# A change to a kernel

A Trainium2 kernel in Tile. Each change is traced through the code before it is run; then its result is given, and at the end why.

## The inputs

From the reference program:

~~~python
D_MODEL = 1024
BATCH = 1
SEQ = 256
DEPTH = 1
D_FF = 2816
A_HEADS = 8
A_HEAD_DIM = 64
A_WIDTH = A_HEADS * A_HEAD_DIM
MOBA_BLOCK = 256
MOBA_TOPK = 3
Q_CHUNK = 64
G_GROUPS = 8
G_CHUNK = 128
G_WIDTH = 512
G_GROUP_DIM = G_WIDTH // G_GROUPS
IN_WIDTH = 3 * A_WIDTH + 2 * G_WIDTH
N_BRANCHES = 2
EPS = 1e-6
kernel_name = "hybrid_moba_gmlp_macaron_block"
_drawn_inputs = setup_inputs
def setup_inputs(seed: int = 0) -> dict:
    key = jax.random.key(seed)
    ks = jax.random.split(key, 24)
    L, D = DEPTH, D_MODEL
    def w(k, shape, fan_in, mult=1.0):
        return jax.random.normal(k, shape, jnp.float32) * (mult * fan_in ** -0.5)
    def gain(k, shape):
        return 1.0 + 0.05 * jax.random.normal(k, shape, jnp.float32)
    def bias(k, shape, s=0.02):
        return s * jax.random.normal(k, shape, jnp.float32)
    return {
        "x": jax.random.normal(ks[0], (BATCH, SEQ, D), jnp.float32),
        "ffn1_norm": gain(ks[1], (L, D)),
        "ffn1_w_gate": w(ks[2], (L, D, D_FF), D),
        "ffn1_w_up": w(ks[3], (L, D, D_FF), D),
        "ffn1_w_down": w(ks[4], (L, D_FF, D), D_FF),
        "mix_norm": gain(ks[5], (L, D)),
        "w_in": w(ks[6], (L, D, IN_WIDTH), D),
        "gmlp_ln_g": gain(ks[7], (L, G_WIDTH)),
        "gmlp_ln_b": bias(ks[8], (L, G_WIDTH)),
        "gmlp_w_s": w(ks[9], (L, G_GROUPS, G_CHUNK, G_CHUNK), G_CHUNK, 0.5),
        "gmlp_b_s": 1.0 + bias(ks[10], (L, G_GROUPS, G_CHUNK), 0.05),
        "w_branch_attn": w(ks[11], (L, A_WIDTH, D), A_WIDTH),
        "w_branch_gmlp": w(ks[12], (L, G_WIDTH, D), G_WIDTH),
        "w_gate": w(ks[13], (L, D, N_BRANCHES * D), D),
        "b_gate": bias(ks[14], (L, N_BRANCHES * D)),
        "w_out": w(ks[15], (L, D, D), D),
        "ffn2_norm": gain(ks[16], (L, D)),
        "ffn2_w_gate": w(ks[17], (L, D, D_FF), D),
        "ffn2_w_up": w(ks[18], (L, D, D_FF), D),
        "ffn2_w_down": w(ks[19], (L, D_FF, D), D_FF),
        "final_norm": gain(ks[20], (D,)),
    }
def setup_inputs(seed=0):
    import zlib
    import numpy as np
    out = dict(_drawn_inputs(seed))
    spreads = {}
    factors = {'gmlp_ln_g': 8.0,
     'gmlp_ln_b': 34.678,
     'gmlp_b_s': 3.592,
     'b_gate': 8.0,
     'ffn2_norm': 3.061}
    for name, (base, spread) in spreads.items():
        noise = np.random.default_rng([zlib.crc32(name.encode()), seed]).standard_normal(out[name].shape)
        drawn = base * np.exp(spread * noise) if base else spread * noise
        out[name] = __import__('jax').numpy.asarray(drawn.astype(out[name].dtype))
    for name, factor in factors.items():
        out[name] = (out[name] * factor).astype(out[name].dtype)
    return out
~~~

## The kernel

This version passes the check below. Parts that the changes do not touch are left out, as marked.

~~~python
from contextlib import ExitStack
import numpy as np
import concourse.bass as bass
import concourse.tile as tile
from concourse import mybir
from concourse._compat import with_exitstack
from concourse.masks import make_identity
F32 = mybir.dt.float32
F32R = mybir.dt.float32r
BF16 = mybir.dt.bfloat16
AF = mybir.ActivationFunctionType
ALU = mybir.AluOpType
AX = mybir.AxisListType
PSUM = bass.MemoryType.PSUM
P = 128
D = 1024
S = 256
NT = S // P
DFF = 2816
KB = D // P
FB = DFF // P
HEADS = 8
HD = 64
AW = HEADS * HD
GG = 8
GW = 512
EPS = 1e-6
UC = 256
CH = 256
NC = DFF // CH
FIRST = 2
RING = 5
RAW = 7
DEEP = RING - 1
ALONE = RING - 2
PAIRED = RING - 3
SEVEN = (0, 2, 4, 6)
REST = [k for k in range(FB) if k // 2 not in SEVEN]
PLAIN = len(REST) // 2
WARM = 17
@with_exitstack
def block_kernel(ctx, tc, t, out):
    nc = tc.nc
    consts = ctx.enter_context(tc.tile_pool(name="consts", bufs=1))
    rawp = ctx.enter_context(tc.tile_pool(name="rawp", bufs=RAW))
    sump = ctx.enter_context(tc.tile_pool(name="sump", bufs=2))
    wp = ctx.enter_context(tc.tile_pool(name="wp", bufs=RING))
    act = ctx.enter_context(tc.tile_pool(name="act", bufs=1))
    tmp = ctx.enter_context(tc.tile_pool(name="tmp", bufs=2))
    small = ctx.enter_context(tc.tile_pool(name="small", bufs=4))
    psum = ctx.enter_context(tc.tile_pool(name="psum", bufs=8, space=PSUM))
    dram = ctx.enter_context(tc.tile_pool(name="dram", bufs=1, space=bass.MemoryType.DRAM))
    def bank(name):
        return psum.tile([P, 512], F32, tag="ps", name=name)
    def by_32(x):
        return x.rearrange("p (q t) -> p q t", t=32)
    def h_block(c):
        return h[:, c // 4, :, c % 4 * 32:(c % 4 + 1) * 32]
    ROW = S + 2 * CH
    front = act.tile([P, 2 * FB * S], F32, tag="aT", name="front")
    def load_front(queue, k, end, c0=0, c1=ROW):
        a, b = KB * (k + c0 > 0) + k * ROW + c0, KB + (end - 1) * ROW + c1
        queue.dma_start(front[:, a:b], t["first"][:, a:b])
    load_front(nc.sync, 0, 1, 0, S + CH)
    load_front(nc.scalar, 0, 1, S + CH, ROW)
    load_front(nc.sync, 1, 2)
    ident = consts.tile([P, P], F32, name="ident")
    make_identity(nc, ident)
    nhalf = consts.tile([P, 1], F32, name="nhalf")
    nc.vector.memset(nhalf, -0.5)
    eps = consts.tile([P, 1], F32, name="eps")
    nc.vector.memset(eps, EPS)
    ones = consts.tile([P, P], F32R, name="ones")
    nc.scalar.activation(ones, ident, AF.Identity, scale=0.0, bias=1.0)
    warm = small.tile([P, 1], F32, tag="warm", name="warm", bufs=1)
    nc.scalar.activation(warm, nhalf, AF.Silu)
    zeros = act.tile([P, S], BF16, tag="ws", name="zeros")
    nc.vector.memset(zeros, 0.0)
    wps = bank("warm")
    for i in range(WARM):
        nc.tensor.matmul(wps[:, :S], zeros[:, :P], zeros, start=True, stop=True)
    units = []
    def add_units(name, n):
        first = len(units)
        units.extend((name, i) for i in range(n))
        return first
    f1 = add_units("f1", 2 * NC)
    f1d = []
    for n in range(PLAIN):
        if n < len(SEVEN):
            f1d.append((len(units), n))
            units.extend([("f1s", n, "single"), ("f1s", n, "sums")])
        f1d.append((len(units), None))
        units.append(("f1d", n))
    mq, mk, mgv = (len(units) + i for i in range(3))
    units.extend((name, i) for i in range(2) for name in ("q", "k", "gv"))
    mu, mv = (add_units(name, 2) for name in ("u", "v"))
    mg = add_units("gate", 8)
    mb = len(units)
    units.extend([("bg", 0), ("ba", 0), ("bg", 1), ("ba", 1)])
    mo = add_units("out", 4)
    f2 = add_units("f2", 2 * NC)
    f2d = []
    for i in range(FB // 2):
        f2d.append(len(units))
        units.extend([("f2d", i, "single"), ("f2d", i, "sums")] if i in SEVEN else [("f2d", i)])
    def kind(i):
        return units[i][2] if len(units[i]) > 2 else None
    parts, raws = {}, {}
    fetched, done_to = [2 * FIRST], [2 * FIRST]
    hold = [None]
    def unit_tile(i):
        a, b = t[units[i][0]].shape[2:]
        shape = {"single": [P, 3, 2, 512], "sums": [P, 4, 2, 512]}.get(kind(i), [P, a, 2, b])
        parts[i] = wp.tile(shape, F32R, tag="w", name=f"w{i}")
    def half(i, hf):
        a = t[units[i][0]].shape[2]
        return slice(hf * a // 2, (hf + 1) * a // 2)
    def fetch_to(n):
        while fetched[0] < min(n, hold[0] or n, 2 * len(units)):
            i, hf = divmod(fetched[0], 2)
            fetched[0] += 1
            if kind(i) == "sums":
                continue
            name, u = units[i][:2]
            _, p, a, b = t[name].shape
            raws[i, hf] = rawp.tile([P, a // 2, b], F32, tag="raw", name=f"raw{i}_{hf}")
            nc.sync.dma_start(raws[i, hf], t[name][u][:, half(i, hf), :])
    def split_half(later=False):
        i, hf = divmod(done_to[0], 2)
        if hf == 0:
            unit_tile(i)
        fetch_to(done_to[0] + RAW)
        done_to[0] += 1
        if kind(i):
            return quarters(i, hf)
        w, sl = parts[i], half(i, hf)
        return split(w[:, sl, 0, :], w[:, sl, 1, :], raws.pop((i, hf)), later)
    def quarters(i, hf):
        w = parts[i]
        if kind(i) == "single":
            r = raws[i, hf].rearrange("p one (n c) -> p (one n) c", c=512)
            r, to = (r, w[:, 1:3]) if hf else (r[:, :1], w[:, :1])
        else:
            if hf == 0:
                (a, b), (c, d) = ([r[:, 0, n:n + 512] for n in (0, 512)] for r in [raws.pop((i - 1, k)) for k in range(2)])
                for k in range(2):
                    raws[i, k] = sump.tile([P, 2, 512], F32, tag="sum", name=f"sum{i}_{k}")
                first, second = raws[i, 0], raws[i, 1]
                nc.vector.tensor_add(first[:, 0], a, b)
                nc.vector.tensor_add(first[:, 1], b, d)
                nc.vector.tensor_add(second[:, 0], first[:, 0], d)
                nc.vector.tensor_add(second[:, 1], second[:, 0], c)
            r, to = raws.pop((i, hf)), w[:, 2 * hf:2 * hf + 2]
        return split(to[:, :, 0, :], to[:, :, 1, :], r)
    def split_to(n):
        while done_to[0] < 2 * min(n, len(units)):
            split_half()
        fetch_to(done_to[0] + RAW)
    def unit(i, ahead=PAIRED):
        split_to(i + 1 + ahead)
        return parts[i]
    def mm_high(ps, st, both, first, last):
        nc.tensor.matmul(ps, st, both.rearrange("p two n -> p (two n)"), start=first, stop=last)
    def mm_low(ps, st, both):
        n = both.shape[-1]
        nc.tensor.matmul(ps[:, n:], st, both[:, 0, :], start=False, stop=False)
    def by_passes(sides, ks=range(KB), K=KB):
        for k in ks:
            if k < K - 1:
                for ps, of in sides:
                    (sh, _), both = of(k)
                    mm_high(ps, sh, both, k == 0, False)
        for k in ks:
            for ps, of in sides:
                (_, sl), both = of(k)
                mm_low(ps, sl, both)
        if K - 1 in ks:
            for ps, of in sides:
                (sh, _), both = of(K - 1)
                mm_high(ps, sh, both, False, True)
    def mm3(ps, st, mv_, first, last):
        (sh, sl), (mh, ml) = st, mv_
        nc.tensor.matmul(ps, sh, mh, start=first, stop=False)
        nc.tensor.matmul(ps, sh, ml, start=False, stop=False)
        nc.tensor.matmul(ps, sl, mh, start=False, stop=last)
    def split(hi, lo, src, later=False):
        nc.scalar.copy(hi, src)
        def rest():
            nc.vector.tensor_sub(lo, src, hi.bitcast(F32))
        return rest if later else rest()
    def alloc_T(name, tags):
        return [act.tile([P, 4, 2, S], F32R, tag=tag, name=f"{name}{c}") for c, tag in enumerate(tags)]
    def both_of(nT, k):
        return nT[k // 4][:, k % 4]
    def block_of(nT, k):
        return both_of(nT, k)[:, 0, :], both_of(nT, k)[:, 1, :]
    def in_order():
        return tc.manual_schedule(engines={mybir.EngineType.DVE, mybir.EngineType.Activation})
    squares = {}
    def square(two, pair, name, tag=None):
        if pair == 0:
            squares[name] = act.tile([P, KB, S], F32, tag=tag, name=f"sq{name}")
        to = squares[name][:, 2 * pair:2 * pair + 2, :]
        if len(two.shape) == 4:
            to = to.rearrange("p b (q t) -> p b q t", t=32)
        nc.scalar.activation(to, two, AF.Square, scale=D ** -0.5)
    def token_sums(name, engine=nc.vector):
        sq = squares[name]
        for n in (4, 2, 1):
            engine.tensor_add(sq[:, :n, :], sq[:, :n, :], sq[:, n:2 * n, :])
    def sum_parts(name):
        sq = squares[name]
        squares[name] = tmp.tile([P, 2, S], F32R, tag="hg", name=f"sqp{name}")
        split(squares[name][:, 0, :], squares[name][:, 1, :], sq[:, 0, :])
    def token_factors(name):
        ps = bank(f"sums{name}")
        nc.tensor.matmul(ps, ones, squares.pop(name).rearrange("p two n -> p (two n)"), start=True, stop=True)
        ms = small.tile([P, NT], F32, tag="ms", name=f"ms{name}")
        for j in range(NT):
            so_far = EPS
            for q in range(2):
                own = tmp.tile([P, P], BF16, tag="own", name=f"own{name}{j}{q}", bufs=1)
                to = ms[:, j:j + 1] if q else small.tile([P, 1], F32, tag="ms1", name=f"ms1{name}{j}")
                nc.vector.tensor_tensor_reduce(own, ps[:, q * S + j * P:q * S + (j + 1) * P], ident, 1.0, so_far,
                                               op0=ALU.mult, op1=ALU.add, accum_out=to)
                so_far = to
        r = small.tile([P, NT], F32, tag="rstd", name=f"rstd{name}")
        nc.gpsimd.tensor_tensor(r, ms, nhalf.to_broadcast([P, NT]), op=ALU.pow)
        return [r[:, j:j + 1] for j in range(NT)]
    HALVES = ((0, 512), (512, 512))
    def high_part(nT, c, gain):
        nc.scalar.activation(by_32(block_of(nT, c)[0]), h_block(c), AF.Identity, scale=gain[:, c:c + 1])
    def low_part(nT, c, gain):
        hi, low = block_of(nT, c)
        nc.vector.scalar_tensor_tensor(by_32(low), h_block(c), gain[:, c:c + 1], by_32(hi).bitcast(F32),
                                       op0=ALU.mult, op1=ALU.subtract)
    def down_features(i0, n_units, both_of_k, scale, gain, nT, name, free, near, behind):
        acc = [bank(f"acc{name}{c}") for c in range(KB)]
        K = 2 * n_units
        def blocks(cs, ks):
            def of(c):
                def at(k):
                    w, sl = parts[i0 + k // 2], slice(c * P, (c + 1) * P)
                    return (w[:, k % 2, 0, sl], w[:, k % 2, 1, sl]), both_of_k(k)
                return at
            by_passes([(acc[c], of(c)) for c in cs], ks, K)
        far = n_units - near
        for i in range(far):
            unit(i0 + i, ALONE if i == far - 1 else PAIRED)
            for cs in ((range(4), range(4, 6), range(6, KB)) if i == 0 else (range(KB),)):
                blocks(cs, (2 * i, 2 * i + 1))
            for then in behind[i:i + 1]:
                then()
        lows = []
        for c in range(KB):
            blocks([c], range(2 * far, K))
            for q in range(2):
                nc.vector.scalar_tensor_tensor(h_block(c), by_32(acc[c][:, q * S:(q + 1) * S]), scale, h_block(c),
                                               op0=ALU.mult, op1=ALU.add)
            high_part(nT, c, gain)
            if c:
                low_part(nT, c - 1, gain)
            if c in (4, KB - 1):
                lows.append(split_half(True))
            if c % 2:
                pair = h[:, c // 4, :, (c - 1) % 4 * 32:(c % 4 + 1) * 32]
                square(pair.rearrange("p q (b t) -> p b q t", t=32), c // 2, name, free)
        low_part(nT, KB - 1, gain)
        for rest in lows:
            rest()
        token_sums(name)
        sum_parts(name)
    def product(banks, name, key, st, w, last):
        first = key not in banks
        if first:
            banks[key] = bank(f"acc{name}" + "_".join(map(str, key)))
        mm3(banks[key], st, w, first, last)
    def seven(name, at, i, tokens_of, acc, shared, ahead=DEEP):
        a, b, d = tokens_of(2 * i, 0), tokens_of(2 * i + 1, 0), tokens_of(2 * i + 1, 1)
        last = i == SEVEN[-1]
        def of(w, n):
            return w[:, n, 0, :], w[:, n, 1, :]
        def form(n):
            return tuple(hidden.forms[i][:, n, two, :] for two in range(2))
        w = unit(at, ahead)
        product(shared, name, (1,), a, of(w, 0), last)
        product(acc, name, (0, 0), b, of(w, 1), False)
        product(acc, name, (0, 512), form(3), of(w, 2), False)
        w = unit(at + 1, ahead)
        product(shared, name, (5,), form(0), of(w, 0), last)
        product(shared, name, (7,), form(1), of(w, 1), last)
        product(shared, name, (6,), form(2), of(w, 2), last)
        product(acc, name, (1, 0), d, of(w, 3), False)
    def settle_seven(name, shared, scale, hh):
        p1, p5, p6, p7 = (shared[n,] for n in (1, 5, 6, 7))
        both = sump.tile([P, 2, 512], F32, tag="sum", name=f"both{name}")
        m, u = both[:, 0], both[:, 1]
        def add(x, by, j, c0):
            to = hh[:, j, c0:c0 + 512]
            nc.vector.scalar_tensor_tensor(to, x, by, to, op0=ALU.mult, op1=ALU.add)
        nc.scalar.copy(u, p1)
        add(p1, scale, 0, 0)
        nc.vector.tensor_add(u, p6, u)
        nc.vector.tensor_add(m, p7, u)
        add(m, scale, 1, 0)
        def rest():
            nc.vector.tensor_add(u, p5, u)
            add(u, -scale, 0, 512)
            nc.vector.tensor_add(m, p5, m)
            add(m, -scale, 1, 512)
        return rest
    def down(at, part_of, scale, hh, name, done, cuts, behind):
        acc, shared = {}, {}
        K = 2 * len(at)
        near = K - 4
        def add(ps, j, c0, n):
            sl = slice(c0, c0 + n)
            nc.vector.scalar_tensor_tensor(hh[:, j, sl], ps, scale, hh[:, j, sl], op0=ALU.mult, op1=ALU.add)
        def tokens_of(k, j):
            return tuple(p[:, j * P:(j + 1) * P] for p in part_of(k))
        def ends(j, c0, k):
            return k == (K - 1 if (c0, 512) in cuts[j] else near - 1)
        for i in range(len(at) - 2):
            if i in SEVEN:
                seven(name, at[i], i, tokens_of, acc, shared)
                if i == SEVEN[-1]:
                    settle_seven(name, shared, scale, hh)()
            else:
                w = unit(at[i], DEEP)
                for kk in range(2):
                    for j in range(NT):
                        for c0, n in HALVES:
                            product(acc, name, (j, c0), tokens_of(2 * i + kk, j),
                                    tuple(w[:, kk, two, c0:c0 + n] for two in range(2)), ends(j, c0, 2 * i + kk))
            for then in behind[i:i + 1]:
                then()
        for j in range(NT):
            for c0, n in HALVES:
                if (c0, n) not in cuts[j]:
                    add(acc[j, c0], j, c0, n)
        for j in range(NT):
            for hf, (c0, n) in enumerate(cuts[j]):
                whole = (c0, n) in HALVES
                ps = acc[j, c0] if whole else bank(f"end{name}{j}{c0}")[:, :n]
                for i in range(len(at) - 2, len(at)):
                    for kk in range(2):
                        k = 2 * i + kk
                        w = unit(at[i])
                        mm3(ps, tokens_of(k, j), tuple(w[:, kk, two, c0:c0 + n] for two in range(2)),
                            not whole and k == near, k == K - 1)
                add(ps, j, c0, n)
                done(hh, j, hf)
    def chunk(i0, nT, name, c, us=range(2), ps=None, apart=1, ahead=ALONE):
        if ps is None:
            ps = [bank(f"{name}_{c}{j}") for j in range(NT)]
        for u in us:
            w = unit(i0 + 2 * c + apart * u, ahead)
            for k in range(4):
                for j in range(NT):
                    st = tuple(p[:, j * P:(j + 1) * P] for p in block_of(nT, 4 * u + k))
                    mm3(ps[j], st, (w[:, k, 0, :], w[:, k, 1, :]), u + k == 0, u == 1 and k == 3)
        return ps
    def from_way(to, way):
        squares32 = way.rearrange("(q r) a n -> r q a n", r=32)
        for a in range(4):
            nc.sync.dma_start(to[32 * a:32 * a + 32], squares32[:, :, a, :])
    def by_token(way):
        return way.rearrange("(j p) a n -> p j (a n)", p=P)
    def settle_in(to, back):
        to = to.rearrange("p k two (q c) -> p two q k c", c=32)
        split(to[:, 0], to[:, 1], back.rearrange("p q (k c) -> p q k c", c=32))
    class Hidden:
        def __init__(self, name):
            self.name = name
            self.aT = act.tile([P, FB, 2, S], F32R, tag="aT", name=f"{name}h")
            self.turned, self.way, self.back, self.forms = {}, {}, {}, {}
        def glu(self, c, ps, rs):
            self.turned[c] = tmp.tile([P, NT, CH], F32, tag="hg", name=f"{self.name}t{c}")
            for j in range(NT):
                sg = tmp.tile([P, CH], F32, tag="s", name=f"{self.name}s{c}{j}")
                nc.scalar.activation(sg, ps[j][:, :CH], AF.Silu, scale=rs[j])
                a = tmp.tile([P, CH], F32, tag="a", name=f"{self.name}a{c}{j}")
                nc.vector.scalar_tensor_tensor(a, ps[j][:, CH:], rs[j], sg, op0=ALU.mult, op1=ALU.mult)
                nc.vector.transpose(self.turned[c][:, j, :], a)
        def blocks(self, p):
            return min(4, FB - 4 * p)
        def leave(self, c):
            p, e = divmod(c, 2)
            n = 32 * self.blocks(p)
            if e == 0:
                self.way[p] = dram.tile([S, 4, n], F32, name=f"{self.name}way{p}")
            nc.sync.dma_start(by_token(self.way[p])[:, :, CH * e:CH * (e + 1)], self.turned.pop(c))
        def arrive(self, p):
            n = 32 * self.blocks(p)
            beside = dict(tag="back", bufs=1) if n == P else dict(tag="hg")
            self.back[p] = tmp.tile([P, S // 32, n], F32, name=f"{self.name}back{p}", **beside)
            from_way(self.back[p], self.way.pop(p))
        def form_behind(self, c, tags):
            p, odd = divmod(c - 4, 2)
            for i in SEVEN if p >= 0 and not odd else ():
                if i // 2 == p:
                    n = SEVEN.index(i)
                    if n % 2 == 0:
                        self.two = act.tile([P, 2, 4, 2, P], F32R, tag=tags[n // 2], name=f"{self.name}forms{n}")
                    self.form(p, i % 2, self.two[:, n % 2])
        def form(self, p, e, to):
            def of(j, k):
                return self.back[p][:, 4 * j:4 * j + 4, 64 * e + 32 * k:64 * e + 32 * (k + 1)]
            f = tmp.tile([P, 4, P], F32, tag="form", name=f"{self.name}form{p}{e}", bufs=1)
            of_f = [f[:, n].rearrange("p (q c) -> p q c", c=32) for n in range(4)]
            nc.vector.tensor_sub(of_f[0], of(1, 1), of(1, 0))
            nc.vector.tensor_sub(of_f[1], of(0, 0), of(1, 0))
            nc.vector.scalar_tensor_tensor(of_f[2], of_f[0], -1.0, of(0, 0), op0=ALU.mult, op1=ALU.subtract)
            nc.vector.tensor_add(of_f[3], of_f[2], of(0, 1))
            split(to[:, :, 0, :], to[:, :, 1, :], f)
            self.forms[2 * p + e] = to
        def settle(self, p):
            settle_in(self.aT[:, 4 * p:4 * p + self.blocks(p)], self.back.pop(p))
        def move(self, c):
            if c:
                self.leave(c - 1)
            if c > 2:
                (self.arrive if c % 2 else self.settle)((c - 3) // 2)
        def rest(self):
            last = NC // 2
            def first():
                self.leave(NC - 1)
                self.arrive(last - 1)
                self.arrive(last)
            return [first, lambda: self.settle(last - 1), lambda: self.settle(last)]
    nT = alloc_T("n1", ("nA", "nB"))
    def inputs_of(rows):
        return rows.rearrange("p (k c) -> p k c", k=KB)[:, :, :S]
    for i in range(FIRST):
        unit_tile(i)
    for k in range(KB):
        if k > 1:
            load_front(nc.sync, k, k + 1)
        row = front[:, KB + k * ROW:KB + (k + 1) * ROW]
        x, w, g = row[:, :S], row[:, S:], front[:, k:k + 1]
        x_hi, x_lo = block_of(nT, k)
        hi, lo = (parts[k // 4][:, k % 4, q, :] for q in range(2))
        def x_high():
            nc.scalar.activation(x_hi, x, AF.Identity, scale=g)
        def x_low():
            nc.vector.scalar_tensor_tensor(x_lo, x, g, x_hi.bitcast(F32), op0=ALU.mult, op1=ALU.subtract)
        with in_order():
            x_high()
            if k == 0:
                nc.vector.tensor_copy(hi[:, :CH], w[:, :CH])
                nc.scalar.copy(hi[:, CH:], w[:, CH:])
            else:
                nc.scalar.copy(hi, w)
            x_low()
            for c in (slice(0, CH), slice(CH, 2 * CH)) if k == 0 else (slice(0, 2 * CH),):
                nc.vector.tensor_sub(lo[:, c], w[:, c], hi[:, c].bitcast(F32))
    fetch_to(2 * FIRST + 6)
    sums = [[bank(f"f1_0{j}") for j in range(NT)]]
    for k in range(KB):
        hi, lo = (parts[k // 4][:, k % 4, q, :] for q in range(2))
        st = [tuple(p[:, j * P:(j + 1) * P] for p in block_of(nT, k)) for j in range(NT)]
        for c in (slice(0, CH), slice(CH, 2 * CH)) if k == 0 else (slice(0, 2 * CH),):
            for j in range(NT):
                nc.tensor.matmul(sums[0][j][:, c], st[j][0], hi[:, c], start=k + c.start == 0, stop=False)
        for j in range(NT):
            nc.tensor.matmul(sums[0][j], st[j][1], hi, start=False, stop=False)
        for j in range(NT):
            nc.tensor.matmul(sums[0][j], st[j][0], lo, start=False, stop=k == KB - 1)
    with in_order():
        x = inputs_of(front[:, KB:KB + KB * ROW])
# ... lines 472 to 477 left out
        sum_parts("1")
        sums.append(chunk(f1, nT, "f1", 1))
        rs = token_factors("1")
        sums.append(chunk(f1, nT, "f1", 2))
        hidden = Hidden("f1")
        for c in range(2):
            hidden.glu(c, sums[c], rs)
    ht1 = act.tile([P, NT, D], F32, tag="nD", name="ht1")
    for j in range(NT):
        nc.sync.dma_start(ht1[:, j, :], t["by_tokens"][j * P:(j + 1) * P, :])
    for c in range(2, NC):
        if c > 2:
            sums.append(chunk(f1, nT, "f1", c, ahead=DEEP))
            hidden.form_behind(c, ("h", "nC"))
            for moved in (1, 2, 3) if c == 3 else (c,):
                hidden.move(moved)
        hidden.glu(c, sums[c], rs)
    cols = consts.tile([P, 2 * KB + GG], F32, name="cols")
    nc.sync.dma_start(cols, t["cols"])
    gain2, gain3, bs = cols[:, :KB], cols[:, KB:2 * KB], cols[:, 2 * KB:]
    wsT = act.tile([P, GG, P], F32, tag="ws", name="wsT")
    nc.sync.dma_start(wsT, t["w_sT"])
    nc.gpsimd.affine_select(out=wsT, in_=wsT, compare_op=ALU.is_ge, fill=0.0, base=0,
                            pattern=[[0, GG], [1, P]], channel_multiplier=-1)
    mask = consts.tile([P, P], F32, name="mask")
    nc.gpsimd.memset(mask, 0.0)
    nc.gpsimd.affine_select(out=mask, in_=mask, compare_op=ALU.is_ge, fill=-3.0e38,
                            base=0, pattern=[[-1, P]], channel_multiplier=1)
    nT2 = alloc_T("n2", ("nA", "nB"))
    h = act.tile([P, 2, S // 32, P], F32, tag="h", name="h")
    with in_order():
        h_way = [dram.tile([S, 4, P], F32, name=f"hway{f}") for f in range(2)]
        means = {}
        def add(f, j, ps):
            x = ht1[:, j, f * 512:(f + 1) * 512]
            nc.vector.scalar_tensor_tensor(x, ps, 0.5, x, op0=ALU.mult, op1=ALU.add)
            turned_h = tmp.tile([P, NT, CH], F32, tag="hg", name=f"turnedh{f}{j}").rearrange("p a n -> p (a n)")
            nc.vector.transpose(turned_h, x)
            nc.sync.dma_start(by_token(h_way[f])[:, j], turned_h)
            ss = small.tile([P, 1], F32, tag="ss", name=f"ss2{f}{j}")
            sq = tmp.tile([P, 512], BF16, tag="sq", name=f"sq2{f}{j}", bufs=1)
            nc.scalar.activation(sq, x, AF.Square, scale=D ** -0.5, accum_out=ss)
            m = small.tile([P, 1], F32, tag="ms", name=f"ms2{f}{j}")
            nc.gpsimd.tensor_add(m, ss, means[j] if f else eps)
            means[j] = m
        def norm_parts(f):
            for c in range(4 * f, 4 * f + 4):
                high_part(nT2, c, gain2)
                low_part(nT2, c, gain2)
        rest = hidden.rest()
        acc, shared, settled = {}, {}, []
        def tokens_of(b, j):
            return tuple(p[:, j * P:(j + 1) * P] for p in (hidden.aT[:, b, 0, :], hidden.aT[:, b, 1, :]))
        for n, (at, s) in enumerate(f1d):
            ahead = 1 if len(SEVEN) * 2 - 2 <= n < len(SEVEN) * 2 else DEEP
            if s is not None:
                seven("down1", at, SEVEN[s], tokens_of, acc, shared, ahead)
                if s == len(SEVEN) - 1:
                    settled.append(settle_seven("down1", shared, 0.5, ht1))
            else:
                w = unit(at, ahead)
                slots = range(4 * units[at][1], 4 * units[at][1] + 4)
                ends = slots[-1] == 2 * len(REST) - 1
                for slot, j in [(x, j) for j in range(NT) for x in slots] if ends else [(x, j) for x in slots for j in range(NT)]:
                    f, b = divmod(slot, len(REST))
                    last = b == len(REST) - 1
                    product(acc, "down1", (j, f * 512), tokens_of(REST[b], j),
                            tuple(w[:, slot % 4, two, :] for two in range(2)), last)
                    if last:
                        add(f, j, acc[j, f * 512])
                        if j == NT - 1:
                            from_way(h[:, f], h_way[f])
                            if f == 0:
                                settled.pop()()
            for then in rest[n:n + 1]:
                then()
            if n == len(f1d) - 3:
                norm_parts(0)
        hold[0] = 2 * mg
        psq = chunk(mq, nT2, "q", 0, [0], apart=3)
        rs2 = []
        for j in range(NT):
            rs2.append(small.tile([P, 1], F32, tag=f"rstd2{j}", name=f"rstd2{j}", bufs=1))
            nc.gpsimd.tensor_tensor(rs2[j], means[j], nhalf, op=ALU.pow)
        psk = chunk(mk, nT2, "k", 0, [0], apart=3)
        norm_parts(1)
        psgv = chunk(mgv, nT2, "gv", 0, [0], apart=3)
        mixed = act.tile([P, 2 * FB, S], F32, tag="aT", name="mixed")
        mix_a, mix_b = mixed[:, :FB], mixed[:, FB:]
        def tokens(blocks):
            return blocks.rearrange("p (j a) t -> p j (a t)", j=NT)
        gates = tokens(mix_a[:, :2 * KB])
        gv, va, ut = tokens(mix_a[:, 16:20]), tokens(mix_b[:, 0:4]), tokens(mix_b[:, 4:8])
        lng, lnb = (mix[:, 20:22].rearrange("p a t -> p (a t)") for mix in (mix_a, mix_b))
        prob = [mix_b[:, 8:12, :].rearrange("p a (b n) -> p (a b) n", b=2), mix_b[:, 12:20, :]]
        gmT, = alloc_T("gm", ("nD",))
        gm_way, gm_turned = dram.tile([S, 4, P], F32, name="gmway"), (lng, lnb)
        on_way = [dram.tile([(j + 1) * P, 4, S], F32, name=f"on_way{j}") for j in range(NT)]
        turned, mix = [], []
        qk_way = [dram.tile([S, 4, P], F32, name=f"qkway{i}") for i in range(2)]
        qk_turned = [tokens(mix_b[:, b:b + 4]) for b in (8, 12)]
        def turn_qk(i, ps):
            by_tokens = tokens(mix_a[:, 8 + 4 * i:12 + 4 * i])
            for j in range(NT):
                nc.scalar.activation(by_tokens[:, j], ps[j], AF.Copy, scale=rs2[j])
                nc.vector.transpose(qk_turned[i][:, j], by_tokens[:, j])
        def scores(j):
            n = (j + 1) * P
            per = 512 // n
            pr2 = prob[j].rearrange("p (a two) n -> p a two n", two=2)
            for a0 in range(0, HEADS // 2, per):
                pair = [bank(f"sc{j}{a0}{two}") for two in range(2)]
                for a in range(per):
                    for two in range(2):
                        r = slice(two * HD, (two + 1) * HD)
                        c = slice((a0 + a) * 32, (a0 + a + 1) * 32)
                        nc.tensor.matmul(pair[two][:, a * n:(a + 1) * n], qT[r, a0 + a, j * P:(j + 1) * P],
                                         kT[r, :n // 32, c], start=True, stop=True)
                for two in range(2):
                    ps = pair[two].rearrange("p (a n) -> p a n", a=per)
                    to = pr2[:, a0:a0 + per, two, :]
                    if j:
                        nc.scalar.copy(to[:, :, :n - P], ps[:, :, :n - P])
                    nc.vector.tensor_add(to[:, :, n - P:], ps[:, :, n - P:],
                                         mask[:, None, :].to_broadcast([P, per, P]))
        def exponents(j):
            mx = small.tile([P, HEADS], F32, tag="mx", name=f"mx{j}")
            nc.vector.tensor_reduce(mx, prob[j], axis=AX.X, op=ALU.max)
            nm = small.tile([P, HEADS], F32, tag="nm", name=f"nm{j}")
            nc.vector.tensor_scalar(nm, mx, -(HD ** -0.5), None, op0=ALU.mult)
            sm = small.tile([P, HEADS], F32, tag="sm", name=f"sm{j}")
            for hd in range(HEADS):
                nc.scalar.activation(prob[j][:, hd, :], prob[j][:, hd, :], AF.Exp, bias=nm[:, hd:hd + 1],
                                     scale=HD ** -0.5, accum_out=sm[:, hd:hd + 1])
            return sm
        def probabilities(j, sm):
            n, pr = (j + 1) * P, prob[j]
            ri = small.tile([P, HEADS], F32, tag="ri", name=f"ri{j}")
            nc.vector.reciprocal(ri, sm)
            nc.vector.tensor_mul(pr, pr, ri[:, :, None].to_broadcast([P, HEADS, n]))
            turned.append(mix_a[:, 2 * KB:2 * KB + 4, :] if j == 0 else
                          act.tile([P, KB, S], F32, tag="nC", name="turned1"))
            nc.vector.transpose(turned[j].rearrange("p b (h c) -> p b h c", c=32),
                                pr.rearrange("p h (b c) -> p b h c", c=32))
        def to_keys(j):
            for b in range(4):
                nc.sync.dma_start(on_way[j][:, b, :].rearrange("(k r) n -> r k n", r=32),
                                  turned[j][32 * b:32 * (b + 1)])
        def by_keys(j):
            for t0 in range(j + 1):
                b0 = 8 + 4 * (j + t0)
                nc.sync.dma_start(mix_b[:, b0:b0 + 4, :], on_way[j][t0 * P:(t0 + 1) * P])
        def spatial():
            mix.extend(bank(f"mix{i}") for i in range(2))
            for g in range(GG):
                nc.tensor.matmul(mix[g // 4][:, g % 4 * P:(g % 4 + 1) * P], wsT[:, g, :],
                                 gv[:, :, g * HD:(g + 1) * HD], start=True, stop=True)
        def gated(j, i):
            c = slice(i * S, (i + 1) * S)
            m = tmp.tile([P, 4, HD], F32, tag="s", name=f"mixb{j}{i}")
            nc.vector.tensor_add(m, mix[i].rearrange("p (g j d) -> p j g d", g=4, j=NT)[:, j],
                                 bs[:, 4 * i:4 * i + 4, None].to_broadcast([P, 4, HD]))
            m2 = tmp.tile([P, S], F32, tag="a", name=f"gm{j}{i}")
            nc.vector.tensor_mul(m2, m.rearrange("p g d -> p (g d)"), ut[:, j, c])
            nc.vector.transpose(gm_turned[j][:, c], m2)
        def gate(g, ps):
            c = slice(g * 512, (g + 1) * 512)
            for j in reversed(range(NT)):
                nc.vector.scalar_tensor_tensor(gates[:, j, c], ps[j], rs2[j], gates[:, 0, c],
                                               op0=ALU.mult, op1=ALU.add)
                nc.scalar.activation(gates[:, j, c], gates[:, j, c], AF.Sigmoid)
        def attend(hp):
            po = bank(f"po{hp}")
            for a in range(2):
                hd = 2 * hp + a
                r, c = slice(a * HD, (a + 1) * HD), slice(hd * 32, (hd + 1) * 32)
                nc.tensor.matmul(po[r, :S], va[:, 0, hd * HD:(hd + 1) * HD], mix_b[:, 8:16, c],
                                 start=True, stop=False)
                nc.tensor.matmul(po[r, P:S], va[:, 1, hd * HD:(hd + 1) * HD], mix_b[:, 16:20, c],
                                 start=False, stop=True)
            split(aoT[:, hp, 0, :], aoT[:, hp, 1, :], po[:, :S])
        def layer_norm(j):
            st = small.tile([P, 6], F32, tag="st", name=f"st{j}")
            nc.vector.bn_stats(st, gv[:, j, :])
            mvr = small.tile([P, 2], F32, tag="mvr", name=f"mvr{j}")
            nc.vector.bn_aggr(mvr, st)
            ve = small.tile([P, 1], F32, tag="ve", name=f"ve{j}")
            nc.vector.tensor_scalar(ve, mvr[:, 1:2], EPS, None, op0=ALU.add)
            r = small.tile([P, 1], F32, tag="lnr", name=f"lnr{j}")
            nc.gpsimd.tensor_tensor(r, ve, nhalf, op=ALU.pow)
            nc.vector.scalar_tensor_tensor(gv[:, j, :], gv[:, j, :], mvr[:, 0:1], lng, op0=ALU.subtract, op1=ALU.mult)
            nc.vector.scalar_tensor_tensor(gv[:, j, :], gv[:, j, :], r, lnb, op0=ALU.mult, op1=ALU.add)
        chunk(mq, nT2, "q", 0, [1], psq, 3)
        turn_qk(0, psq)
# ... lines 672 to 675 left out
        q_back = tmp.tile([P, S // 32, P], F32, tag="back", name="qback", bufs=1)
        from_way(q_back, qk_way[0])
        qk = act.tile([P, 2, 4 * S], F32, tag="nC", name="qk")
# ... lines 679 to 681 left out
        nc.sync.dma_start(lnb, t["ln_b"].to_broadcast([P, GW]))
        hold[0] = None
        fetch_to(done_to[0] + RAW)
        chunk(mgv, nT2, "gv", 0, [1], psgv, 3)
# ... lines 686 to 700 left out
        sums = [exponents(j) for j in range(NT)]
# ... lines 702 to 717 left out
        gm_back = tmp.tile([P, S // 32, P], F32, tag="back", name="gmback", bufs=1)
# ... lines 719 to 723 left out
        m_way = [dram.tile([S, 4, UC // 4], F32, name=f"mway{p}") for p in range(4)]
        m_turned = {}
        m_back = [mix_b[:, b:b + 2].rearrange("p a (q n) -> p (a q) n", n=UC // 4) for b in (8, 10, 12, 14)]
        def branch(ps, w, of, j, c):
            for k in range(4):
                st = tuple(p[:, j * P:(j + 1) * P] for p in block_of([of], k))
                mm3(ps, st, tuple(w[:, k, two, c] for two in range(2)), k == 0, k == 3)
        def settle(p):
            for b in range(2):
                k = 2 * p + b
                settle_in(mT[k // 4][:, k % 4:k % 4 + 1], m_back[p][:, :, b * 32:(b + 1) * 32])
        def merge(hf):
            w = unit(mb + 2 * hf, ALONE)
            for j in range(NT):
                ps = bank(f"pg{hf}{j}")
                branch(ps, w, gmT, j, slice(512))
                m = gates[:, j, D + 512 * hf:D + 512 * (hf + 1)]
                nc.vector.tensor_mul(m, ps, m)
                if hf:
                    settle(j)
            w = unit(mb + 2 * hf + 1, PAIRED if hf else ALONE)
            for p in (2 * hf, 2 * hf + 1):
                m_turned[p] = tmp.tile([P, NT, UC], F32, tag="hg", name=f"mt{p}")
# ... lines 747 to 766 left out
        sums = [chunk(f2, nT3, "f2", 0), chunk(f2, nT3, "f2", 1, [0])]
        rs = token_factors("3")
        chunk(f2, nT3, "f2", 1, [1], sums[1])
        squares32 = act.tile([P, KB, KB, 32], F32, tag="nB", name="squares32")
# ... lines 771 to 775 left out
    hd = dram.tile([S, D], F32, name="hd")
    ht = act.tile([P, NT, D], F32, tag="nA", name="ht")
    for c in range(2, NC):
        ps = chunk(f2, nT3, "f2", c, ahead=DEEP)
# ... lines 780 to 791 left out
        elif c == 7:
            gain4 = act.tile([P, D], F32, tag="ws", name="gain4")
# ... lines 794 to 796 left out
    def done3(new, j, i):
        c0, n = last_cuts[j][i]
        sl = slice(c0, c0 + n)
        if i == 0:
            o[j] = act.tile([P, 2 * D], F32, tag=f"n{'CD'[j]}", name=f"o{j}")
        last = c0 + n == D
        ss = small.tile([P, 1], F32, tag="ss", name=f"ss4{j}{i}")
        sq = tmp.tile([P, 512], BF16, tag="sq", name=f"sq4{j}{i}", bufs=1)
# ... lines 805 to 810 left out
        if not last:
            m = small.tile([P, 1], F32, tag="ms", name=f"ms4{j}{i}")
# ... lines 813 to 815 left out
        r = small.tile([P, 1], F32, tag="rstd", name=f"rstd4{j}")
        nc.gpsimd.tensor_tensor(r, ss, nhalf, op=ALU.pow)
        y, rows = o[j][:, :D], slice(j * P, (j + 1) * P)
# ... lines 819 to 831 left out
def _packed(inputs):
    def cols(w, k, c):
        kk, n = w.shape
        return w.reshape(kk // P, P, n // c, c).transpose(2, 1, 0, 3)
    def by_half(w):
        return w.reshape(2, KB // 2, P, -1).transpose(0, 2, 1, 3)
    def rows(w):
        kk, n = w.shape
        return w.reshape(kk // (2 * P), 2, P, n).transpose(0, 2, 1, 3)
    def columns(g, n):
        return g.reshape(n, P).T
# ... lines 843 to 855 left out
    def chunks(w):
        return w.reshape(2, 4, P, -1, 512).transpose(3, 0, 2, 1, 4).reshape(-1, P, 4, 512)
    turned = np.arange(D).reshape(4, 2, 4, P // 4).transpose(1, 0, 2, 3).reshape(-1)
    down1 = a["ffn1_w_down"][0][hidden][:, turned]
    first = np.concatenate([columns(a["ffn1_norm"][0][order], KB), by_k.reshape(P, -1)], 1)
# ... lines 861 to 881 left out
def kernel(**inputs):
# ... lines 883 to 886 left out
    for name, a in _packed(inputs).items():
        arrays[f"in_{name}"] = a
        t[name] = nc.dram_tensor(f"in_{name}", a.shape, mybir.dt.from_np(a.dtype), kind="ExternalInput").ap()
    out = nc.dram_tensor("out_dram", (S, D), F32, kind="ExternalOutput").ap()
# ... lines 891 to 896 left out
~~~

## The check

Each version is built for the chip and then run in the instruction-level simulator with its race detector on. The run must end, and the outputs must be finite and agree with the reference within bounds. A version can fail by a data race, a semaphore race, a deadlock, NaN or inf, wrong values, a read of memory that it has not written, or a refusal by the build. The simulator fills memory that was never written with NaN and refuses most reads of bytes that still belong to an earlier tile. Tile gives a tile its slot at its first write; tiles of one tag take their slots in the order in which the code first writes them, while other ready work may be reordered; a deadlock over slots is found when the kernel is built.

## Change 1, to the kernel above

~~~diff
--- before.py
+++ after.py
@@ -184,6 +184,29 @@
         nc.tensor.matmul(ps, sh, mh, start=first, stop=False)
         nc.tensor.matmul(ps, sh, ml, start=False, stop=False)
         nc.tensor.matmul(ps, sl, mh, start=False, stop=last)
+    wrote = {}
+    def half_product(ps, st, mv_, lower, first, last):
+        rows = slice(P // 2, P) if lower else slice(P // 2)
+        (sh, sl), (mh, ml) = st, mv_
+        for i, (s, m) in enumerate(((sh, mh), (sh, ml), (sl, mh))):
+            yield nc.tensor.matmul(ps, s[rows], m[rows], start=first and i == 0, stop=last and i == 2)
+    def after(ins, other, reason):
+        tc.add_manual_dep(ins.ins, other.ins.name,
+                          mybir.DependencyInfo(mybir.DependencyClass.Sync, mybir.DependencyReason.DATA), reason=reason)
+    def step(x, y):
+        (kx, *x), (ky, *y) = x, y
+        was = [at for key, lower in ((kx, False), (ky, True)) for by, at in [wrote.get(key, (lower, None))] if by != lower]
+        for n, (one, other) in enumerate(zip(half_product(*x[:3], False, *x[3:]), half_product(*y[:3], True, *y[3:]))):
+            if n == 0:
+                for done in was:
+                    after(one, done, "the other half is through")
+        done = nc.gpsimd.nop()
+        after(done, other, "half a product is through")
+        wrote[kx], wrote[ky] = (False, done), (True, done)
+    def quad(jobs):
+        a, b, c, d = jobs
+        for n, two in enumerate(((a, b), (c, d), (b, a), (d, c))):
+            step(*((*job[:4], job[4] and n < 2, job[5] and n > 1) for job in two))
     def split(hi, lo, src, later=False):
         nc.scalar.copy(hi, src)
         def rest():
@@ -329,10 +352,15 @@
             else:
                 w = unit(at[i], DEEP)
                 for kk in range(2):
-                    for j in range(NT):
-                        for c0, n in HALVES:
-                            product(acc, name, (j, c0), tokens_of(2 * i + kk, j),
-                                    tuple(w[:, kk, two, c0:c0 + n] for two in range(2)), ends(j, c0, 2 * i + kk))
+                    k = 2 * i + kk
+                    jobs = []
+                    for j, c0 in ((0, 0), (1, 512), (0, 512), (1, 0)):
+                        first = (j, c0) not in acc
+                        if first:
+                            acc[j, c0] = bank(f"acc{name}{j}{c0}")
+                        jobs.append(((name, j, c0), acc[j, c0], tokens_of(k, j),
+                                     tuple(w[:, kk, two, c0:c0 + 512] for two in range(2)), first, ends(j, c0, k)))
+                    quad(jobs)
             for then in behind[i:i + 1]:
                 then()
         for j in range(NT):
~~~

### Trace

1. The diff, hunk by hunk.
- Hunk 1 adds `wrote`, `half_product` (three matmuls on rows 0:64 or 64:128 of both operands), `after` (a manual Sync edge), `step` (two half products interleaved, then a `nc.gpsimd.nop()`), and `quad`. It touches PSUM banks of tag "ps", the TensorE queue and the GpSimd queue.
- Hunk 2, in `down`, replaces four full `product` calls per k by one `quad` over the banks `acc[0,0]`, `acc[1,512]`, `acc[0,512]`, `acc[1,0]`.

2. Which trips run the new code. `down` is used for f2d, with 11 entries, so K = 22, `near` = 18 and i runs 0..8. i = 0, 2, 4, 6 go to `seven`; i = 1, 3, 5, 7, 8 go to `quad`. The call of `down` and `last_cuts` are left out.

3. Bank allocation and `first`. At i = 0 `seven` opens `acc[0,0]`, `acc[0,512]` and `acc[1,0]` with `first`, plus four shared banks. At i = 1, kk = 0, only `acc[1,512]` is new, so only job b has `first` = True. The count is 4 + 4 = 8 banks, as before, against `bufs=8`. No slot deadlock arises from the count.

4. Flags in `quad`. The steps are n=0 (a upper, b lower), n=1 (c upper, d lower), n=2 (b upper, a lower), n=3 (d upper, c lower). Each job gets one upper and one lower half, so all 128 rows of the contraction are summed. Job b starts at n=0 with `start=first and i == 0`, on its lower half; at n=2 `job[4] and n < 2` is False, so the upper half accumulates. The output is the whole bank, 128 partitions by 512 columns, so the one `start` clears and sets all its bits. `stop` falls at n = 2 or 3 on the last matmul. `x[:3]` is (ps, st, mv_) and `x[3:]` is (first, last), which matches `half_product`. The values are right if the accesses are ordered.

5. Operand legality. Both operands start at partition 0 or 64, the same for stationary and moving, and the output starts at partition 0. The Trainium skill, "TensorE: Matmul & The Clock Gate", states that the row tile follows the operands' start partition, one of 0/32/64/96. Rows 64:128 are a legal row tile, and `scores` feeds such slices too. A `nop` on GpSimd touches no memory.

6. The hazard that arises. The Trainium skill, "PSUM — Partial Sum Buffer", states that two row tiles may not access one bank at the same time and that software has to synchronise them; queue order is not enough there. Inside one step the upper tile writes bank kx and the lower tile bank ky, always different banks. The question is each bank's change of half.

7. First `quad` by hand (i = 1, kk = 0), `wrote` empty.
- n=0: `wrote.get(key, (lower, None))` gives `by == lower`, so `was` is empty. nop N0 waits on `other`, the third lower matmul into b. `wrote[a]=(False,N0)`, `wrote[b]=(True,N0)`.
- n=1: `was` is empty; N1 waits on the third lower matmul into d.
- n=2: kx = b wants upper, was True; ky = a wants lower, was False. `was` = [N0, N0]. The first `one` (b upper) waits on N0.
- n=3: the first `one` (d upper) waits on N1.
The second `quad` (kk = 1): n=0 has a upper with `wrote[a]=(True,N2)` and b lower with `(False,N2)`, so it waits on N2; n=1 waits on N3. Every change of half has an edge, two steps back.

8. Does the edge cover both banks? After the `zip` loop `other` is the last lower matmul; the last `one` was issued just before it. The TensorE page cited in step 5 states that matmuls start and end in program order, so an increment on the last one covers the earlier ones. Completion of `other` therefore implies completion of the last `one`, provided Tile keeps `one` before `other` in the queue. They write different tiles, and no printed line orders them: the printed `down` has no `in_order`, which in any case names only DVE and Activation.

9. The waiting side. Only `one` at n == 0 carries `after(one, done, ...)`. The first `other` of the step has no manual edge. At n=2 `other` is a lower, writing the bank that a upper wrote at n=0. Its protection is to sit behind `one` (b upper) in the TensorE queue, whose wait blocks the queue. Does anything keep it there? `one` writes b, `other` writes a; they share no tile written. `one` depends on N0, which is reached by a TensorE to GpSimd to TensorE round trip. For bank a `other` depends only on the earlier write to it, same engine, queue order. The scheduler may reorder ready work.

10. Timing of that gap. Between the end of step n=0 and the start of n=2 lie the six matmuls of n=1, each 512 columns, at least 216 ns per matmul when warm and overlapped in pairs, so some 650 ns or more. A semaphore read costs 50 to 100 ns. N0 is then done before `one` of n=2 is at the head, so `one` is ready and precedes `other` in code order. The scheduler has a reason to pass it only if N0 is late. GpSimd in this phase has little printed work: `pow` in `done3` comes after the quads. More risky is hoisting during step n=0 or n=1 when operands arrive late: `w` is split by halves, kk by kk, and all jobs of one kk need the same half, so priority order likely holds. The gap stays possible, not certain.

11. Is the nop a valid relay? N0 is a sequencer instruction with a wait on the matmul's completion increment, then its own increment. The PSUM page warns against a nop trailing a matmul on the same engine; here the nop is on another engine and waits on the producer's semaphore first. The chain is sound.

12. Borders with full matmuls. At i = 1 the first half writes follow `seven`'s full-row matmuls; at i = 2 `seven` writes `acc[0,0]` after a lower's write at n=2, with three matmuls to `shared[1,]` between. A full-row matmul uses all rows of the array, so it is no second row tile running beside a half; whether the race detector treats a change of tiling mode as ordered, the Trainium skill does not say. At i = 3 `wrote[a]=(True,N2)` of the earlier quad adds a wait long since met. After i = 8 the halves that stand whole in `cuts` are first written on by the full-row `mm3` of the last two entries; `add` reads each bank on VectorE under Tile's own read-after-write edge to the last writers.

13. Deadlock? Each nop waits on an earlier matmul and each waiting matmul on an earlier nop; edges run forward in code order. GpSimd work queued ahead of a nop depends on nothing later in `down`. No cycle appears.

14. Weighing. Flags, banks and operands close at steps 3 to 5. No fault is certain. The riskiest access is the first `other` of steps n=2 and n=3, a lower-tile write into a bank last written by the upper tile; it is closed by `after(one, done, "the other half is through")` together with TensorE program order. A reordering of `other` ahead of `one` would give a PSUM bank conflict, the likeliest failure. The forecast is a pass, with a data race second.

Verdict before the run: it passes the check (chance of passing: 57 in 100).

### Result

The version passed the check. It also gave the right result on a Trainium2 chip.

## Why change 1 passed

A near version failed with a data race:

~~~text
PsumBankConflict: PSUM bank conflict (core 0): PE WRITE(f1_10_283) and the earlier PE WRITE(f1_10_283) both use PSUM bank 1, partitions 0-31, and nothing orders them: the earlier instruction is PE instruction #89 and engine PE is only synchronized with PE instructions through #0. PSUM collision: two Tensor Engine matmuls from different row tiles (stationary operands at SBUF partitions 0 and 64, tiling mode 64x128) write the same PSUM bank quadrant (partitions 0-127 and 0-127) without ordering. The PE array runs different row tiles of one tiling mode concurrently; on trn2 this is NRT error 1004 (PSUM_COLLISION) at 4 or more fp32 columns per matmul and silently wrong sums at 1-2 columns.
[cut]
~~~

From that version to this one (the hunks that bear on the fault; 3 others are left out):

~~~diff
--- before.py
+++ after.py
@@ -185,21 +185,27 @@
         nc.tensor.matmul(ps, sh, ml, start=False, stop=False)
         nc.tensor.matmul(ps, sl, mh, start=False, stop=last)
-    def passes(job, rows, phase):
-        ps, (sh, sl), (mh, ml), first, last = job
-        for i, (st, mv_) in enumerate(((sh, mh), (sh, ml), (sl, mh))):
-            yield lambda i=i, st=st, mv_=mv_: nc.tensor.matmul(
-                ps, st[rows], mv_[rows], start=first and phase == 0 and i == 0, stop=last and phase == 1 and i == 2)
-    def products(jobs):
-        jobs = list(jobs)
-        top, bottom = slice(0, P // 2), slice(P // 2, P)
-        while jobs:
-            if len(jobs) == 1 or jobs[0][0] is jobs[1][0]:
-                mm3(*jobs.pop(0))
-                continue
-            a, b = jobs.pop(0), jobs.pop(0)
-            for phase, (x, y) in enumerate(((top, bottom), (bottom, top))):
-                for one, other in zip(passes(a, x, phase), passes(b, y, phase)):
-                    one()
-                    other()
+    wrote = {}
+    def half_product(ps, st, mv_, lower, first, last):
+        rows = slice(P // 2, P) if lower else slice(P // 2)
+        (sh, sl), (mh, ml) = st, mv_
+        for i, (s, m) in enumerate(((sh, mh), (sh, ml), (sl, mh))):
+            yield nc.tensor.matmul(ps, s[rows], m[rows], start=first and i == 0, stop=last and i == 2)
+    def after(ins, other, reason):
+        tc.add_manual_dep(ins.ins, other.ins.name,
+                          mybir.DependencyInfo(mybir.DependencyClass.Sync, mybir.DependencyReason.DATA), reason=reason)
+    def step(x, y):
+        (kx, *x), (ky, *y) = x, y
+        was = [at for key, lower in ((kx, False), (ky, True)) for by, at in [wrote.get(key, (lower, None))] if by != lower]
+        for n, (one, other) in enumerate(zip(half_product(*x[:3], False, *x[3:]), half_product(*y[:3], True, *y[3:]))):
+            if n == 0:
+                for done in was:
+                    after(one, done, "the other half is through")
+        done = nc.gpsimd.nop()
+        after(done, other, "half a product is through")
+        wrote[kx], wrote[ky] = (False, done), (True, done)
+    def quad(jobs):
+        a, b, c, d = jobs
+        for n, two in enumerate(((a, b), (c, d), (b, a), (d, c))):
+            step(*((*job[:4], job[4] and n < 2, job[5] and n > 1) for job in two))
     def split(hi, lo, src, later=False):
         nc.scalar.copy(hi, src)
@@ -348,7 +352,14 @@
             else:
                 w = unit(at[i], DEEP)
-                products(product(acc, name, (j, c0), tokens_of(2 * i + kk, j),
-                                 tuple(w[:, kk, two, c0:c0 + n] for two in range(2)), ends(j, c0, 2 * i + kk))
-                         for kk in range(2) for j in range(NT) for c0, n in HALVES)
+                for kk in range(2):
+                    k = 2 * i + kk
+                    jobs = []
+                    for j, c0 in ((0, 0), (1, 512), (0, 512), (1, 0)):
+                        first = (j, c0) not in acc
+                        if first:
+                            acc[j, c0] = bank(f"acc{name}{j}{c0}")
+                        jobs.append(((name, j, c0), acc[j, c0], tokens_of(k, j),
+                                     tuple(w[:, kk, two, c0:c0 + 512] for two in range(2)), first, ends(j, c0, k)))
+                    quad(jobs)
             for then in behind[i:i + 1]:
                 then()
@@ -374,7 +385,8 @@
         for u in us:
             w = unit(i0 + 2 * c + apart * u, ahead)
-            products((ps[j], tuple(p[:, j * P:(j + 1) * P] for p in block_of(nT, 4 * u + k)),
-                      (w[:, k, 0, :], w[:, k, 1, :]), u + k == 0, u == 1 and k == 3)
-                     for k in range(4) for j in range(NT))
+            for k in range(4):
+                for j in range(NT):
+                    st = tuple(p[:, j * P:(j + 1) * P] for p in block_of(nT, 4 * u + k))
+                    mm3(ps[j], st, (w[:, k, 0, :], w[:, k, 1, :]), u + k == 0, u == 1 and k == 3)
         return ps
     def from_way(to, way):
~~~

The easiest place to break is each bank's change of row tile inside `quad`: job a writes from rows 0:64 at n=0 and from rows 64:128 at n=2. The deciding rule comes from the Trainium skill, "PSUM — Partial Sum Buffer": two row tiles of one tiling mode must not write one bank × quadrant together, and software has to order them. The message agrees.

`after(one, done, "the other half is through")` supplies the order. `done` is the GpSimd nop that waits on the last matmul of the step that last wrote those banks. Matmuls start and end in program order (the Trainium skill, "TensorE: Matmul & The Clock Gate"), so that one wait covers both banks, where Tile keeps each `one` ahead of its `other` in the queue; the first `other` of a step has no wait of its own.

The near version's `passes` and `products` swapped `(top, bottom)` for `(bottom, top)` with no wait. The message names `f1_10_283`, the bank `chunk` opens for c = 1, j = 0, with stationary operands at partitions 0 and 64. The pair lies across such a swap, between the two phases of a job or between one k and the next; the message does not say which.

The passing version returns `chunk` to full-row `mm3`, which has no second row tile, so that site is cured by removal, not by the edge. No message shows `down` failing; `quad` without the edge is not run.

The trace in hindsight. Steps 6 to 9 decided it.

Step 10 is false in "at least 216 ns per matmul": the TensorE page gives about 131 ns sustained at N=512, so 650 ns is no floor. Its timing argument was a guess about the scheduler.

Step 12 is false in "three matmuls to `shared[1,]` between": the six of n=3 also intervene, nine in all.

Steps 2 and 9 rested partly on lines left out, step 2 on the call of `down`.

The pass shows that the detector found no conflict from the queue order of `one` and `other` (steps 8, 9) or at the borders with full-row matmuls (step 12), in this build. The chip run gave the right result; other schedules are not run.

To carry over. When a change splits a matmul's contraction into row tiles that accumulate in one PSUM bank, follow each bank through every switch between tiles of that tiling mode and find a wait on the earlier tile's completion or an explicit drain. TensorE queue order alone does not separate them.
